# A change to a kernel

A Trainium2 kernel in raw Bass for eight cores. Each change is traced through the code before it is run; then its result is given, and at the end why.

## The inputs

From the reference program:

~~~python
D_MODEL = 1024
BATCH = 8
SEQ = 2048
DEPTH = 1
D_CONV = 1024
CONV_W = 3
N_HEADS = 16
HEAD_DIM = 64
N_KV = 4
GROUP = N_HEADS // N_KV
D_ATT = N_HEADS * HEAD_DIM
D_KV = N_KV * HEAD_DIM
CMP_LEN = 32
CMP_STRIDE = 16
CMP_HID = 128
SLC_LEN = 64
N_SEL = 8
WINDOW = 512
Q_BLOCK = 64
N_MIXERS = 2
NORM_EPS = 1e-6
SPLITS = (D_CONV, D_CONV, D_CONV, D_CONV,
          D_ATT,
          D_KV, D_KV, D_KV, D_KV, D_KV, D_KV,
          3 * N_HEADS,
          D_ATT,
          N_MIXERS * D_MODEL)
N_IN = 4 * D_CONV + 2 * D_ATT + 6 * D_KV + 3 * N_HEADS + N_MIXERS * D_MODEL
def setup_inputs(seed: int = 0) -> dict:
    key = jax.random.key(seed)
    ks = jax.random.split(key, 16)
    nrm = lambda k, shape, scale: jax.random.normal(k, shape, jnp.float32) * scale
    return {
        "x": nrm(ks[0], (BATCH, SEQ, D_MODEL), 1.0),
        "norm_w": 1.0 + nrm(ks[1], (DEPTH, D_MODEL), 0.02),
        "w_in": nrm(ks[2], (DEPTH, D_MODEL, N_IN), D_MODEL ** -0.5),
        "conv_w": nrm(ks[3], (DEPTH, CONV_W, D_CONV), CONV_W ** -0.5),
        "conv_b": nrm(ks[4], (DEPTH, D_CONV), 0.02),
        "cmp_pe_k": nrm(ks[5], (DEPTH, CMP_LEN, HEAD_DIM), 0.1),
        "cmp_pe_v": nrm(ks[6], (DEPTH, CMP_LEN, HEAD_DIM), 0.1),
        "cmp_w1_k": nrm(ks[7], (DEPTH, CMP_LEN * HEAD_DIM, CMP_HID), (CMP_LEN * HEAD_DIM) ** -0.5),
        "cmp_w2_k": nrm(ks[8], (DEPTH, CMP_HID, HEAD_DIM), CMP_HID ** -0.5),
        "cmp_w1_v": nrm(ks[9], (DEPTH, CMP_LEN * HEAD_DIM, CMP_HID), (CMP_LEN * HEAD_DIM) ** -0.5),
        "cmp_w2_v": nrm(ks[10], (DEPTH, CMP_HID, HEAD_DIM), CMP_HID ** -0.5),
        "w_proj_a": nrm(ks[11], (DEPTH, D_CONV, D_MODEL), D_CONV ** -0.5),
        "w_proj_b": nrm(ks[12], (DEPTH, D_ATT, D_MODEL), D_ATT ** -0.5),
        "w_out": nrm(ks[13], (DEPTH, D_MODEL, D_MODEL), D_MODEL ** -0.5),
        "final_norm_w": 1.0 + nrm(ks[14], (D_MODEL,), 0.02),
    }
~~~

## The kernel

This version passes the check below. Parts that the changes do not touch are left out, as marked.

~~~python
from collections import namedtuple
import ml_dtypes
import numpy as np
import concourse.bass as bass
import concourse.mybir as mybir
from concourse.bass_utils import run_bass_kernel_spmd
F32 = mybir.dt.float32
BF16 = mybir.dt.bfloat16
AF = mybir.ActivationFunctionType
ALU = mybir.AluOpType
D = 1024
T = 2048
NH = 16
NG = 4
HD = 64
NEG = -30000.0
EPS = 1e-6
O_HA, O_B, O_C, O_ZA, O_Q = 0, 1024, 2048, 3072, 4096
O_KC, O_VC, O_KS, O_VS, O_KW, O_VW = 5120, 5376, 5632, 5888, 6144, 6400
O_GN, O_ZB, O_GM = 6656, 6704, 7728
NCMP = 127
def _bf16r(x):
    u = np.ascontiguousarray(x, dtype=np.float32).view(np.uint32).astype(np.uint64)
    r = ((u + 0x7FFF + ((u >> 16) & 1)) >> 16) << 16
    return (r & 0xFFFFFFFF).astype(np.uint32).view(np.float32)
def _consts():
    c = {}
    c["ident"] = np.eye(128, dtype=np.float32)
    k = np.arange(128)[:, None]
    t = np.arange(128)[None, :]
    c["tri"] = np.stack([np.where(k <= t, 0.0, NEG), np.where(k > t, 0.0, NEG)], 1).astype(np.float32)
    tt = np.arange(T)
    key = np.arange(T)
    alk = np.stack([np.ones(T), np.ones(T), 64.0 * (key // 64), 64.0 * (key // 64), key % 64, key % 64, 64.0 * (key // 64), key % 64]).astype(np.float32)
    E = NEG * (key[None, :] // 64 == np.arange(32)[:, None]).astype(np.float32)
    c["kaug_s"] = np.concatenate([alk, np.zeros((24, T), np.float32), E], 0)
    c["kaug_w"] = np.concatenate([alk, np.zeros((24, T), np.float32)], 0)
    pc = 16 * np.arange(NCMP) + 31
    alc = np.stack([np.ones(NCMP), np.ones(NCMP), 64.0 * (pc // 64), 64.0 * (pc // 64), pc % 64, pc % 64, 64.0 * (pc // 64), pc % 64]).astype(np.float32)
    blk = np.arange(NCMP)[None, :]
    row = np.arange(32)[:, None]
    kc = np.stack([np.concatenate([alc, np.zeros((24, NCMP)), NEG * (blk == 32 * tg - 1 + row)], 0) for tg in range(4)], 1)
    c["kaug_c"] = np.tile(kc[:, :, None, :], (1, 1, NG, 1)).reshape(64, 4, NG * NCMP).astype(np.float32)
    newest = (tt - 31) // 16
    c["stair"] = (newest[None, :] < 32 * (tt[None, :] // 512) - 1 + row).astype(np.float32)
    slopes = np.exp2(-8.0 * np.arange(1, NH + 1, dtype=np.float64) / NH).astype(np.float32)
    qal = np.zeros((8, NH, T), np.float32)
# ... lines 48 to 54 left out
        qal[0, h], qal[1, h] = ahi, alo
        qal[2, h], qal[3, h], qal[4, h], qal[5, h] = shi, slo, shi, slo
        qal[6, h], qal[7, h] = slo2, slo2
# ... lines 58 to 62 left out
    vcc = np.concatenate([np.ones((NCMP, 1), np.float32), ov], 1)
    c["vcc"] = np.tile(vcc[:, None, :], (1, NG, 1))
# ... lines 65 to 67 left out
    F = np.where(forced, 100.0, np.where(j <= cur, 0.0, -100.0)).astype(np.float32)
    c["fimp"] = np.ascontiguousarray(F.reshape(16, 128, 32).transpose(1, 0, 2))
    return {n: np.ascontiguousarray(a).astype(ml_dtypes.bfloat16) for n, a in c.items()}
_CONST_SHAPES = {"ident": [128, 128], "tri": [128, 2, 128], "kaug_s": [64, T], "kaug_w": [32, T],
                 "kaug_c": [64, 4, NG * NCMP], "stair": [32, T], "qal": [8, NH, T], "vcc": [NCMP, NG, 33],
                 "fimp": [128, 16, 32]}
_IN_SHAPES = {"x": [T, D], "nw_b": [128, D], "conv_wT": [128, 8, 3], "conv_bT": [128, 8],
              "w_att": [14, 128, 8, 256], "w_conv": [8, 4, 128, 8, 128], "w_tail": [4, 4, 128, 8, 256], "w_gn": [128, 8, 48],
              "wo": [2, 128, 8, 512], "pe_k": [128, 16, 2], "pe_v": [128, 16, 2], "w1k": [128, 16, 128], "w1v": [128, 16, 128],
              "w2k": [128, 64], "w2v": [128, 64], "fnw_b": [128, D]}
NX = 10
JOB_BANKS = 3
# ... lines 80 to 82 left out
CONV_UNITS = [0, 2, 2, 3, 0, 2, 2, 3, 0, 2, 2, 3, 1, 3, 3, 4]
CONV_KINDS = "hcab"
WA_BLOCKS = ["KC", "VC", ("Q", 0), ("KV", 0), ("Z", 0)]
for _g in range(1, NG):
    WA_BLOCKS += [("KV", _g), ("Q", _g), ("Z", _g)]
def _plan_steps():
    segs, n, c, w = {}, 0, 0, 0
    held = {}
    def step(seg, kind, G, hl, rs, first, last, acc):
        nonlocal n
        tg = G % 4
        pieces, off = [], 0
# ... lines 95 to 101 left out
        if last:
            held[acc] = (kind, c if kind == "c" else w)
    def compressed(seg, G, hl, acc):
        nonlocal c
        step(seg, "c", G, hl, (0,), True, True, acc)
        c += 1
    def add(seg, kind, G, hl, banks, nxt=None):
        nonlocal w
        acc = w % 2
        for pos, rs in enumerate(banks):
            step(seg, kind, G, hl, rs, pos == 0, pos == len(banks) - 1, acc)
            if nxt is not None and pos == (0 if len(banks) == 3 else 2):
                compressed(seg, nxt, hl, 1 - acc)
        w += 1
    for hl in range(4):
        compressed(-1, 0, hl, hl % 2)
    for G in range(16):
        tg = G % 4
        for hl in range(4):
            add(G, "w", G, hl, [(-1,), (0,), (-4, 1), (-3, 2), (-2, 3)] if tg else [(0,), (1, 3), (2,)])
        for hl in range(4):
            add(G, "s", G, hl, [(r,) for r in range(-4 * tg, 1)] + [(1, 3), (2,)], G + 1 if G < 15 else None)
    return segs
def _parts(kind):
    return 4 if kind == "n" else 8
def _plan_jobs(segs):
    by_seg = {-2: [], -1: [(kind, 0, tg) for tg in range(4) for kind in "KV"]}
    for tg in range(4):
# ... lines 130 to 132 left out
    for G in range(16):
        g, tg = G // 4, G % 4
# ... lines 135 to 161 left out
        for pos, (kind, a, b) in enumerate(by_seg[seg]):
# ... lines 163 to 170 left out
SEGS = _plan_steps()
STEPS = [s for seg in sorted(SEGS) for s in SEGS[seg]]
N_STEPS = len(STEPS)
JOBS, QUOTA = _plan_jobs(SEGS)
FRONT = [j for j in JOBS if j.seg == -2]
DENSE = [j for j in JOBS if j.seg > -2]
JOB = {(j.kind, j.a, j.b): j for j in JOBS}
TAPS = {}
for _j in DENSE:
    if _j.kind == "c":
        for _k in range(3):
            TAPS.setdefault(min(_j.n + 1 + _k, JOB["b", _j.a, _j.b].n), []).append((_j, _k))
TAIL = [(half, cp, 2 * half + i, 2 * cp + e) for half in range(2) for cp in range(4) for i in range(2) for e in range(2)]
SEG_END = {seg: SEGS[seg][-1].n + 1 for seg in SEGS}
def build_nc():
    nc = bass.Bass("TRN2", target_bir_lowering=False)
    dr = {}
    for n, s in list(_IN_SHAPES.items()) + list(_CONST_SHAPES.items()):
        dr[n] = nc.dram_tensor(n, s, BF16 if n in _CONST_SHAPES else F32, kind="ExternalInput").ap()
    out_d = nc.dram_tensor("out", [T, D], F32, kind="ExternalOutput").ap()
    a_d = nc.dram_tensor("scr_a", [8, 128, T], BF16, kind="Internal").ap().rearrange("k p t -> p k t")
    b_d = nc.dram_tensor("scr_b", [8, 128, T], BF16, kind="Internal").ap().rearrange("k p t -> p k t")
# ... lines 193 to 195 left out
    PS = [nc.alloc_psum_tensor("psb%d" % i, [128, 512], F32) for i in range(8)]
    psbf = lambda i: PS[i][:, :].bitcast(BF16)
    total = 212000 // 32 * 32
    arena = nc.alloc_sbuf_tensor("s_arena", [128, total // 4], F32)
    base = nc.sbuf_base - total
    place = {"at": 0, "end": total}
    def ar(n, shp, dt):
        size = -(-int(np.prod(shp[1:])) * (4 if dt == F32 else 2) // 32) * 32
        t = nc.alloc_sbuf_tensor_at("s_" + n, shp, dt, offset=base + place["at"])
        place["at"] += size
        assert place["at"] <= place["end"], (n, place["at"], place["end"])
        return t
    hT = ar("hT", [128, 8, T], BF16)
    ident = ar("ident", [128, 128], BF16)
    cwT = ar("cwT", [128, 8, 3], F32)
    cbT = ar("cbT", [128, 8], F32)
    stat = ar("stat", [128, 112], F32)
    at_KS = place["at"]
    KSs = [ar("KS%d" % i, [128, T], BF16) for i in range(2)]
    KWs = [ar("KW%d" % i, [96, T], BF16) for i in range(2)]
    at_Q = place["at"]
    Q = ar("Q", [128, 4, T], BF16)
    at_V = place["at"]
    V2s = [ar("V2%d" % i, [128, 16, 2, 65], BF16) for i in range(2)]
# ... lines 220 to 222 left out
    at_u = place["at"]
    u = ar("u", [128, 2 + T], F32)
    at_M1 = place["at"]
    tri = ar("tri", [128, 2, 128], BF16)
    gates = ar("gates", [128, 16, 48], F32)
    KC = ar("KC", [128, 4, NG * NCMP], BF16)
    VC = ar("VC", [NCMP, NG, 97], BF16)
# ... lines 230 to 240 left out
    top8 = ar("top8", [128, 4, 8], F32)
    negws = [ar("negw%d" % i, [128, 4, 32], BF16) for i in range(2)]
    rsc = ar("rsc", [128, 8], F32)
    at_M1_end = place["at"]
    at_M2 = place["at"]
    O_sts = [ar("O_st%d" % i, [128, 3, 4, 4, 65], F32) for i in range(2)]
    zsil = [ar("zsil%d" % i, [128, 4, 256], F32) for i in range(2)]
# ... lines 248 to 266 left out
    wgn = ar("wgn", [128, 8, 48], BF16)
# ... lines 268 to 272 left out
    xns = [nc.alloc_sbuf_tensor_at("s_xn%d" % i, [128, D], BF16, offset=base + at_u + 2048 * i) for i in range(4)]
    def wslot(n, off, shp):
        return nc.alloc_sbuf_tensor_at("s_" + n, shp, BF16, offset=base + off)
    at_wa = at_V + 2 * 4160
# ... lines 277 to 287 left out
    fnw = ar("fnw", [128, D], F32)
# ... lines 289 to 293 left out
    wt = [wslot("wt%d" % i, off, [128, 8, 256]) for i, off in enumerate(tail_at)]
    tas, tbs, mixs = [a0, a1], [b0, b1], [mix0, mix1]
    sem = nc.alloc_semaphore
    l_id, l_cst, l_kcvc, l_aug, l_cw1, l_gn, l_nw, l_fnw = [sem("ld_" + n) for n in ("ident", "cst", "kcvc", "kaug", "w1", "wgn", "nw", "fnw")]
    l_x = [sem("ld_x%d" % i) for i in range(NX)]
    l_q = [sem("ld_qaug%d" % i) for i in range(4)]
    l_wa = [sem("ld_wa%d" % i) for i in range(4)]
# ... lines 301 to 306 left out
    t_a = [sem("st_a%d" % i) for i in range(3)]
    t_b = [sem("st_b%d" % i) for i in range(2)]
    t_out = [sem("st_out%d" % i) for i in range(2)]
    s_zero, s_cw = sem("zero_rows"), sem("conv_w_half")
    s_ms, s_rt, s_rs, s_xn, s_xT, s_hTe, s_hTo = [sem(n) for n in ("meansq", "rms", "rrms", "xn", "xT", "hT_even", "hT_odd")]
    s_gn, s_gat = sem("gn_mm"), sem("gates")
    s_job = sem("dense_mm")
    s_kce, s_kco, s_q, s_k, s_v = [sem(n) for n in ("kcvc_even", "kcvc_odd", "Q", "KSKW", "V2")]
    s_zt, s_zs, s_nq, s_oT = [sem(n) for n in ("z_tanh", "zsil", "Qsel", "obT")]
    s_has, s_u, s_y0, s_y1, s_y2, s_st, s_sz, s_yb, s_oa = [sem(n) for n in ("has", "u", "y_tap2", "y_tap1", "y_tap0", "sz_tanh", "sz", "y_gate", "out_a")]
    s_pb, s_pbe, s_cm, s_hid, s_c2, s_kcv = [sem(n) for n in ("pebias_mm", "pebias", "cmp_mm", "cmp_hid", "cmp2_mm", "KCVC")]
    s_S, s_exp, s_pv, s_O = [sem(n) for n in ("scores", "exp", "pv", "O_unit")]
# ... lines 319 to 325 left out
    def wa_last_job(i):
        name = WA_BLOCKS[i]
        if name == "KC":
            return JOB["kc", 1, 3]
        if name == "VC":
            return JOB["kc", 3, 3]
        kind, g = name
        return {"Q": JOB["Q", 4 * g + 3, 1], "KV": JOB["V", g, 3]}.get(kind) or JOB["z", 4 * g + 3, 1]
    def tcols(tg):
        return slice(tg * 512, (tg + 1) * 512)
    def read_out(j):
        return {"kc": (s_kce, 2 * j.i + 2), "Q": (s_q, 2 * j.i + 2), "K": (s_k, 2 * j.i + 2),
                "V": (s_v, j.i + 1), "z": (s_zs, j.i + 1), "n": (s_nq, 4 * j.i + 4), "o": (s_oT, j.i + 1),
                "h": (s_has, j.i + 1), "c": (s_u, j.i + 1), "a": (s_sz, j.i + 1), "b": (s_yb, j.i + 1)}[j.kind]
    def pe_transpose_x(tt):
        tensor.wait_ge(s_xn, tt + 1)
        if tt >= 2:
            tensor.wait_ge((s_hTe, s_hTo)[tt % 2], tt // 2)
        pv = psbf(tt % 2)
        for k in range(8):
            mm = tensor.transpose(pv[:, k * 128:(k + 1) * 128], xns[tt % 4][:, k * 128:(k + 1) * 128], ident[:, :])
        mm.then_inc(s_xT, 1)
# ... lines 348 to 362 left out
                    tensor.wait_ge(l_wa[slot], 16 * wa_at["Q", j.a // 4][1])
# ... lines 364 to 420 left out
        for tt in range(4):
            pe_transpose_x(tt)
        dense = pe_dense(FRONT, 4)
        for tg in range(4):
# ... lines 425 to 434 left out
    def pe_gates():
        tensor.wait_ge(l_gn, 16)
        for tt in range(16):
            for k in range(8):
                mm = tensor.matmul(PS[6 + tt // 8][:, (tt % 8) * 48:(tt % 8 + 1) * 48], hT[:, k, tt * 128:(tt + 1) * 128],
                                   wgn[:, k, :], start=(k == 0), stop=(k == 7))
            mm.then_inc(s_gn, 1)
    def pe_compress(dense):
        pe_gates()
        tensor.wait_ge(l_cw1, 16 * 6)
        tensor.wait_ge(s_kce, 32)
        tensor.wait_ge(s_kco, 32)
        tensor.wait_ge(s_q, 12)
        for which, (w1, pe_) in enumerate(((w1k, pek), (w1v, pev))):
# ... lines 449 to 451 left out
        def second(e):
            tensor.wait_ge(s_hid, e + 1)
            if e >= 2:
                tensor.wait_ge(s_kcv, e - 1)
            if e % 2 == 0:
                tensor.matmul(PS[2][0:64, 0:NCMP], w2k[:, :], hids[0][:, 0:NCMP], start=True, stop=True).then_inc(s_c2, 1)
            else:
                tensor.matmul(PS[3][0:NCMP, 0:64], hids[1][:, 0:NCMP], w2v[:, :], start=True, stop=True).then_inc(s_c2, 1)
        for e in range(8):
            src, w1 = ((kcTs, w1k), (vcTs, w1v))[e % 2]
# ... lines 462 to 472 left out
    def pe_scores(s):
        bank, q0 = PS[s.n % 3], s.tg * 512
        if s.kind == "c":
            m = 32 * s.tg + 31
            mm = tensor.matmul(bank[0:m, :], KC[:, s.tg, s.g * NCMP:s.g * NCMP + m], Q[:, s.hl, q0:q0 + 512], start=True, stop=True)
        else:
            if s.kind == "s" and s.first:
                tensor.wait_ge(s_nq, 4 * s.G + s.hl + 1)
            K, rows = (KSs[s.g % 2], 128) if s.kind == "s" else (KWs[s.g % 2], 96)
            for p in s.pieces:
                up = p.r >= 0
                lo = s.kind == "w" and 0 <= p.r + 4 <= 3
                c1 = p.off + 128 * (p.hi - p.lo + 1)
                mm = tensor.matmul(bank[:, p.off:c1], K[0:rows, p.kt * 128:(p.kt + 1) * 128],
                                   Q[0:rows, s.hl, q0 + 128 * p.lo:q0 + 128 * (p.hi + 1)], start=True, stop=not (up or lo))
                if up:
                    mm = tensor.matmul(bank[:, p.off:p.off + 128], ident[:, :], tri[:, 0, :], start=False, stop=True)
                if lo:
                    mm = tensor.matmul(bank[:, c1 - 128:c1], ident[:, :], tri[:, 1, :], start=False, stop=True)
        mm.then_inc(s_S, 1)
    def pe_pv(s):
        tensor.wait_ge(s_exp, s.n + 1)
        P, acc = Pbs[s.n % 4], PS[3 + s.acc]
        if s.before:
            kind, i = s.before
            if kind == "c":
                tensor.wait_ge(s_ci, i + 1)
            else:
                tensor.wait_ge(s_O, i + 1)
        if s.kind == "c":
            m = 32 * s.tg + 31
            for i in range(4):
                mm = tensor.matmul(acc[:, i * 97:(i + 1) * 97], P[0:m, i * 128:(i + 1) * 128], VC[0:m, s.g, :], start=True, stop=True)
        else:
            vb = 0 if s.kind == "s" else 1
            for p in s.pieces:
                for i in range(p.lo, p.hi + 1):
                    at = p.off + 128 * (i - p.lo)
                    mm = tensor.matmul(acc[:, i * 65:(i + 1) * 65], P[:, at:at + 128], V2s[s.g % 2][:, p.kt, vb, :],
                                       start=(s.first and p.off == 0 and i == p.lo), stop=(s.last and i == p.hi), skip_group_check=True)
        mm.then_inc(s_pv, 1)
    def pe_attention(dense):
        tensor.wait_ge(s_kcv, 8)
        tensor.wait_ge(l_kcvc, 16 * 2)
        tensor.wait_ge(l_cst, 16 * 4)
        tensor.wait_ge(l_aug, 16 * 4)
        tensor.wait_ge(s_zero, 4)
        tensor.wait_ge(s_pbe, 2)
        tensor.wait_ge(s_q, 12)
        tensor.wait_ge(l_q[0], 16 * 2)
        for s in STEPS:
            if s.G < 15 and s.kind == "w" and s.first and s.hl == 0:
                tensor.wait_ge(l_q[(s.G + 1) % 4], 16 * 2 * ((s.G + 1) // 4 + 1))
                tensor.wait_ge(s_q, 4 * (s.G + 2))
            if s.kind == "w" and s.first and s.hl == 0:
                tensor.wait_ge(s_k, 8 * s.g + 2 * s.tg + 2)
                tensor.wait_ge(s_v, 4 * s.g + s.tg + 1)
            pe_scores(s)
            for _ in range(QUOTA[s.n] - (16 if s.n == 0 else 0)):
# ... lines 532 to 536 left out
    def tail_bank(m):
        return (m % 64) % 6
    def out_banks(tt):
        return ((6, 7), (0, 1), (2, 3), (4, 5))[tt % 4]
    def pe_out(tt):
# ... lines 542 to 546 left out
        if tt == 0:
            tensor.wait_ge(l_wo, 16 * 2)
            tensor.wait_ge(s_oT, 16)
        if tt >= 4:
            tensor.wait_ge(s_xadd, 2 * (tt - 3))
# ... lines 552 to 562 left out
        for it, (half, cp, tg, c) in enumerate(TAIL):
# ... lines 564 to 591 left out
    def act_square(tt):
        scalar.wait_ge(l_x[tt % NX], 16 * (tt // NX + 1))
        scalar.activation(junk[:, :], xts[tt % NX][:, :], AF.Square, scale=1.0 / 32, accum_out=stat[:, tt:tt + 1]).then_inc(s_ms, 1)
        scalar.wait_ge(s_ms, tt + 1)
        scalar.activation(stat[:, 16 + tt:17 + tt], stat[:, tt:tt + 1], AF.Sqrt, bias=EPS).then_inc(s_rt, 1)
    def act_hT(tt):
        scalar.wait_ge(s_xT, tt + 1)
        scalar.copy(hT[:, :, tt * 128:(tt + 1) * 128], psbf(0).rearrange("p (k t) -> p k t", k=8)).then_inc(s_hTe, 1)
    def act_job(j):
        if j.kind in ("K", "V", "n", "o", "c", "b"):
# ... lines 602 to 626 left out
        for tt in range(4):
# ... lines 628 to 635 left out
        for tg in range(4):
# ... lines 637 to 647 left out
    def act_gates():
        for hf in range(2):
            scalar.wait_ge(s_gn, 8 * hf + 8)
            scalar.activation(gates[:, 8 * hf:8 * hf + 8, :], PS[6 + hf][:, 0:384].rearrange("p (t c) -> p t c", t=8),
                              AF.Sigmoid).then_inc(s_gat, 1)
    def act_compress():
        act_gates()
        for which in range(2):
            scalar.wait_ge(s_pb, which + 1)
            scalar.copy(stat[:, 48 + which:49 + which], PS[4 + which][:, 0:1]).then_inc(s_pbe, 1)
        scalar.wait_ge(s_pbe, 2)
        for e in range(8):
            scalar.wait_ge(s_cm, e + 1)
            if e >= 2:
                scalar.wait_ge(s_c2, e - 1)
            scalar.activation(hids[e % 2][:, 0:NCMP], PS[e % 2][:, 0:NCMP], AF.Silu, bias=stat[:, 48 + e % 2:49 + e % 2]).then_inc(s_hid, 1)
# ... lines 664 to 681 left out
        def mean_square(tt):
            scalar.wait_ge(s_xadd, 2 * tt + 2)
            scalar.activation(junk2[:, :], xr[tt % 4][:, :], AF.Square, scale=1.0 / 32, accum_out=stat[:, 50 + tt:51 + tt]).then_inc(s_fs, 1)
            scalar.wait_ge(s_fs, tt + 1)
            scalar.activation(stat[:, 70 + tt:71 + tt], stat[:, 50 + tt:51 + tt], AF.Sqrt, bias=EPS).then_inc(s_fq, 1)
# ... lines 687 to 697 left out
    def dve_xn(tt):
        vector.wait_ge(s_rt, tt + 1)
        vector.reciprocal(stat[:, 32 + tt:33 + tt], stat[:, 16 + tt:17 + tt]).then_inc(s_rs, 1)
        vector.wait_ge(s_rs, tt + 1)
        if tt >= 4:
            vector.wait_ge(s_xT, tt - 3)
        vector.scalar_tensor_tensor(out=xns[tt % 4][:, :], in0=xts[tt % NX][:, :], scalar=stat[:, 32 + tt:33 + tt],
                                    in1=nwb[:, :], op0=ALU.mult, op1=ALU.mult).then_inc(s_xn, 1)
    def dve_job(j):
        if j.kind == "Q":
            return
        if j.kind == "z":
            vector.wait_ge(s_zt, j.i + 1)
            if j.a >= 2:
                vector.wait_ge(s_ob, 4 * (j.a - 1))
            vector.scalar_tensor_tensor(out=zsil[j.a % 2][:, 2 * j.b:2 * j.b + 2, :], in0=zth[j.i % 2].rearrange("p (i c) -> p i c", i=2),
                                        scalar=1.0, in1=PS[j.slot][:, :].rearrange("p (i c) -> p i c", i=2),
                                        op0=ALU.add, op1=ALU.mult).then_inc(s_zs, 1)
            return
        if j.kind == "h":
# ... lines 718 to 729 left out
        elif j.kind == "K":
            vector.tensor_copy(KSs[j.a % 2][0:64, tcols(j.b)], PS[j.slot][0:64, :]).then_inc(s_k, 1)
            vector.tensor_copy(KWs[j.a % 2][0:64, tcols(j.b)], PS[j.slot][64:128, :]).then_inc(s_k, 1)
        elif j.kind == "V":
            vector.tensor_copy(V2s[j.a % 2][:, 4 * j.b:4 * j.b + 4, :, 0:64],
                               PS[j.slot][:, :].rearrange("p (i b d) -> p i b d", i=4, b=2)).then_inc(s_v, 1)
        elif j.kind == "n":
            for hl in range(4):
                vector.tensor_copy(Q[96:128, hl, tcols(j.a % 4)], psbf(j.slot)[0:32, 0:512]).then_inc(s_nq, 1)
        elif j.kind == "o":
            dve_obt(j.a, j.slot)
        elif j.kind == "c":
# ... lines 742 to 750 left out
            if j.i >= 3:
                vector.wait_ge(t_a[j.i % 3], 16 * (j.i // 3))
            vector.tensor_tensor(oas[j.i % 3][:, :], y[p][:, :], sz[p][:, :], op=ALU.mult).then_inc(s_oa, 1)
    def dve_tap(j, k):
        o, ct, p = 2 + j.b * 512, j.a, j.i % 2
        if k == 0:
            vector.wait_ge(s_u, j.i + 1)
            if j.i >= 2:
                vector.wait_ge(s_oa, j.i - 1)
            vector.tensor_scalar(y[p][:, :], u[:, o:o + 512], cwT[:, ct, 2:3], cbT[:, ct:ct + 1], op0=ALU.mult, op1=ALU.add).then_inc(s_y0, 1)
        elif k == 1:
            vector.wait_ge(s_y0, j.i + 1)
            vector.scalar_tensor_tensor(out=y[p][:, :], in0=u[:, o - 1:o + 511], scalar=cwT[:, ct, 1:2], in1=y[p][:, :],
                                        op0=ALU.mult, op1=ALU.add).then_inc(s_y1, 1)
        else:
            vector.wait_ge(s_y1, j.i + 1)
            vector.scalar_tensor_tensor(out=y[p][:, :], in0=u[:, o - 2:o + 510], scalar=cwT[:, ct, 0:1], in1=y[p][:, :],
                                        op0=ALU.mult, op1=ALU.add).then_inc(s_y2, 1)
    def dve_obt(G, slot):
        if G >= 2:
            vector.wait_ge(t_b[G % 2], 16 * (G // 2))
        vector.tensor_copy(obs[G % 2][:, :, :], psbf(slot).rearrange("p (j t) -> p j t", j=2)).then_inc(s_oT, 1)
    def dve_hT(tt):
        vector.wait_ge(s_xT, tt + 1)
        vector.tensor_copy(hT[:, :, tt * 128:(tt + 1) * 128], psbf(1).rearrange("p (k t) -> p k t", k=8)).then_inc(s_hTo, 1)
    def dve_front():
        vector.wait_ge(l_nw, 16)
        for tt in range(6):
            dve_xn(tt)
# ... lines 780 to 782 left out
        for tg in range(4):
# ... lines 784 to 792 left out
    def dve_compress():
        vector.wait_ge(l_kcvc, 16 * 2)
        for g in range(NG):
            vector.wait_ge(s_c2, 2 * g + 1)
            vector.tensor_copy(KC[0:64, :, g * NCMP:(g + 1) * NCMP],
                               PS[2][0:64, 0:NCMP].unsqueeze(1).to_broadcast([64, 4, NCMP])).then_inc(s_kcv, 1)
            vector.wait_ge(s_c2, 2 * g + 2)
            vector.tensor_copy(VC[:, g, 0:64], PS[3][0:NCMP, 0:64]).then_inc(s_kcv, 1)
    def dve_cmp(s):
        c, acc = s.c, PS[3 + s.acc][:, 0:388].rearrange("p (i c) -> p i c", i=4)
        vector.wait_ge(s_pv, s.n + 1)
        if s.G >= 3:
            vector.wait_ge(s_pr, 4 * (s.G - 2))
        vector.tensor_copy(O_sts[s.G % 3][:, 0, :, s.hl, :], acc[:, :, 0:65]).then_inc(s_oc, 1)
        vector.tensor_scalar(rsc[:, 0:4], acc[:, :, 64], 1e-30, None, op0=ALU.max).then_inc(s_r1, 1)
        vector.wait_ge(s_r1, c + 1)
        vector.reciprocal(rsc[:, 4:8], rsc[:, 0:4]).then_inc(s_r2, 1)
        vector.wait_ge(s_r2, c + 1)
        share = rsc[:, 4:8].unsqueeze(2).to_broadcast([128, 4, 32])
        dst = impacc if s.hl == 0 else impt
        vector.tensor_tensor(dst[:, :, :], acc[:, :, 65:97], share, op=ALU.mult).then_inc(s_ci, 1)
        if s.hl:
            vector.wait_ge(s_ci, c + 1)
            if s.hl > 1:
                vector.wait_ge(s_im, 3 * s.G + s.hl - 1)
            vector.tensor_tensor(impacc[:, :, :], impacc[:, :, :], impt[:, :, :], op=ALU.add).then_inc(s_im, 1)
        if s.hl == 3:
            vector.wait_ge(s_im, 3 * s.G + 3)
            vector.tensor_tensor(impm[:, :, :], impacc[:, :, :], fimp[:, 4 * s.tg:4 * s.tg + 4, :], op=ALU.add).then_inc(s_impm, 1)
            vector.wait_ge(s_impm, s.G + 1)
            for i in range(4):
                vector.max(top8[:, i, :], impm[:, i, :]).then_inc(s_top, 1)
            vector.wait_ge(s_top, 4 * s.G + 4)
            vector.tensor_tensor(negws[s.G % 2][:, :, :], impm[:, :, :], top8[:, :, 7:8].to_broadcast([128, 4, 32]),
                                 op=ALU.is_lt).then_inc(s_sel, 1)
    def dve_unit(s):
        vector.wait_ge(s_pv, s.n + 1)
        if s.G >= 3:
            vector.wait_ge(s_pr, 4 * (s.G - 2))
        O_st = O_sts[s.G % 3]
        vector.tensor_copy(O_st[:, 1 if s.kind == "s" else 2, :, s.hl, :],
                           PS[3 + s.acc][:, 0:260].rearrange("p (i c) -> p i c", i=4)).then_inc(s_O, 1)
        if s.kind == "s" and s.hl == 3:
            vector.wait_ge(s_O, s.w + 1)
            vector.wait_ge(s_oc, 4 * s.G + 4)
            vector.tensor_scalar(coef[:, :, :, :], O_st[:, :, :, :, 64], 1e-30, None, op0=ALU.max).then_inc(s_cf1, 1)
            vector.wait_ge(s_cf1, s.G + 1)
            if s.G:
                vector.wait_ge(s_pr, 4 * s.G)
            vector.reciprocal(coef2[:, :, :, :], coef[:, :, :, :]).then_inc(s_cf2, 1)
            vector.wait_ge(s_cf2, s.G + 1)
            vector.tensor_tensor(coef2[:, :, :, :], coef2[:, :, :, :],
                                 gates[:, 4 * s.tg:4 * s.tg + 4, 12 * s.g:12 * s.g + 12].rearrange("p i (h b) -> p b i h", b=3),
                                 op=ALU.mult).then_inc(s_cf3, 1)
    def dve_attention():
        vector.wait_ge(l_cst, 16 * 4)
        vector.tensor_scalar(cwT[:, :, :], cwT[:, :, :], 0.5, None, op0=ALU.mult).then_inc(s_cw, 1)
        vector.tensor_scalar(cbT[:, :], cbT[:, :], 0.5, None, op0=ALU.mult).then_inc(s_cw, 1)
        vector.wait_ge(s_gat, 2)
        vector.tensor_scalar(gates[:, :, :], gates[:, :, :], 0.5, None, op0=ALU.mult).then_inc(s_cw, 1)
        vector.wait_ge(s_cw, 3)
        vector.memset(u[:, 0:2], 0.0).then_inc(s_cw, 1)
        vector.wait_ge(s_cw, 4)
        pos = 0
        for n in range(2, N_STEPS + 2):
# ... lines 858 to 862 left out
                dve_cmp(s)
            elif s.last:
                dve_unit(s)
            for j, k in TAPS.get(n, ()):
                dve_tap(j, k)
        for j in DENSE[pos:]:
            dve_job(j)
    def dve_residual(tt):
        banks = out_banks(tt)
        vector.wait_ge(s_po, tt + 1)
        vector.wait_ge(l_xr[tt % 4], 16 * (tt // 4 + 1))
        for hf in range(2):
            cols = slice(hf * 512, (hf + 1) * 512)
            vector.tensor_tensor(xr[tt % 4][:, cols], PS[banks[hf]][:, :], xr[tt % 4][:, cols], op=ALU.add).then_inc(s_xadd, 1)
    def dve_final(tt):
        vector.wait_ge(s_fq, tt + 1)
        vector.reciprocal(stat[:, 90 + tt:91 + tt], stat[:, 70 + tt:71 + tt]).then_inc(s_fr, 1)
        vector.wait_ge(s_fr, tt + 1)
        vector.wait_ge(s_xadd, 2 * tt + 2)
        if tt >= 2:
            vector.wait_ge(t_out[tt % 2], 16 * (tt // 2))
        if tt == 0:
            vector.wait_ge(l_fnw, 16)
        vector.scalar_tensor_tensor(out=os_[tt % 2][:, :], in0=xr[tt % 4][:, :], scalar=stat[:, 90 + tt:91 + tt], in1=fnw[:, :],
                                    op0=ALU.mult, op1=ALU.mult).then_inc(s_fo, 1)
    def dve_tail():
        for it, (half, cp, tg, c) in enumerate(TAIL):
# ... lines 890 to 910 left out
    def load_wa(i):
        if i >= 4:
            gpsimd.wait_ge(s_job, wa_last_job(i - 4).k + 1)
        gpsimd.dma_start(out=wa[i % 4][:, :, :], in_=dr["w_att"][i]).then_inc(l_wa[i % 4], 16)
    def load_conv(ct):
        for i, kind in enumerate(CONV_KINDS):
            s = 4 * (ct % 2) + i
            if ct >= 2:
                gpsimd.wait_ge(s_job, JOB[kind, ct - 2, 3].k + 1)
            gpsimd.dma_start(out=wc[s][:, :, :], in_=dr["w_conv"][ct, i]).then_inc(l_wc[s], 16)
    def load_tail(i):
        gpsimd.dma_start(out=wt[i][:, :, :], in_=dr["w_tail"][i // 4, i % 4]).then_inc(l_wt[i], 16)
    def pool_front():
        gpsimd.wait_ge(l_x[0], 16)
        for i in range(3):
            load_wa(i)
        gpsimd.memset(Q[64:96, 0:2, :], 0.0).then_inc(s_zero, 1)
        gpsimd.memset(Q[64:96, 2:4, :], 0.0).then_inc(s_zero, 1)
        for i, V2 in enumerate(V2s):
            gpsimd.wait_ge(s_zero, 2 + i)
            gpsimd.memset(V2[:, :, :, 64:65], 1.0).then_inc(s_zero, 1)
        gpsimd.wait_ge(s_xn, 8)
        gpsimd.dma_start(out=wgn[:, :, :], in_=dr["w_gn"]).then_inc(l_gn, 16)
        for tile, name in ((pek, "pe_k"), (pev, "pe_v"), (w1k, "w1k"), (w1v, "w1v"), (w2k, "w2k"), (w2v, "w2v")):
            gpsimd.dma_start(out=tile[...], in_=dr[name]).then_inc(l_cw1, 16)
        load_wa(3)
        load_conv(0)
        gpsimd.wait_ge(s_zero, 4)
    def pool_combine(G):
        O_st, tg = O_sts[G % 3], G % 4
        gpsimd.wait_ge(s_cf3, G + 1)
        for i in range(4):
            n = 4 * G + i
            if n:
                gpsimd.wait_ge(s_o2, n)
            gpsimd.tensor_tensor(prod[:, :, :, :], O_st[:, :, i, :, 0:64],
                                 coef2[:, :, i, :].unsqueeze(3).to_broadcast([128, 3, 4, 64]), op=ALU.mult).then_inc(s_pr, 1)
            gpsimd.wait_ge(s_pr, n + 1)
            if n:
                gpsimd.wait_ge(s_ob, n)
            gpsimd.tensor_tensor(o4[:, :], prod[:, 0, :, :].rearrange("p h d -> p (h d)"),
                                 prod[:, 1, :, :].rearrange("p h d -> p (h d)"), op=ALU.add).then_inc(s_o1, 1)
            gpsimd.wait_ge(s_o1, n + 1)
            gpsimd.tensor_tensor(o4[:, :], o4[:, :], prod[:, 2, :, :].rearrange("p h d -> p (h d)"), op=ALU.add).then_inc(s_o2, 1)
            gpsimd.wait_ge(s_o2, n + 1)
            gpsimd.wait_ge(s_zs, 2 * G + i // 2 + 1)
            if G:
                gpsimd.wait_ge(s_job, JOB["o", G - 1, 0].k + 1)
            gpsimd.tensor_tensor(obts[i][:, :], o4[:, :], zsil[G % 2][:, i, :], op=ALU.mult).then_inc(s_ob, 1)
    def pool_attention():
        for G in range(16):
# ... lines 962 to 976 left out
            if G == 12:
                gpsimd.wait_ge(s_pv, SEG_END[11])
                for i in range(5):
                    load_tail(i)
            if G == 13:
                gpsimd.wait_ge(s_job, JOB["Q", 15, 1].k + 1)
                load_tail(5)
        gpsimd.wait_ge(s_job, JOB["b", 6, 3].k + 1)
        load_tail(7)
        gpsimd.wait_ge(s_job, JOB["z", 15, 1].k + 1)
        load_tail(6)
        pool_combine(15)
        gpsimd.wait_ge(s_job, JOB["b", 7, 3].k + 1)
        gpsimd.wait_ge(s_S, N_STEPS)
        gpsimd.wait_ge(s_pv, N_STEPS)
        gpsimd.wait_ge(s_ob, 64)
        for i in range(8, 16):
            load_tail(i)
        for hf in range(2):
            gpsimd.dma_start(out=wos[hf][:, :, :], in_=dr["wo"][hf]).then_inc(l_wo, 16)
    def sp_qaug(G):
        s = G % 4
        if G >= 4:
            sync.wait_ge(s_S, SEG_END[G - 4])
        sync.dma_start(out=Q[96:128, :, tcols(s)], in_=dr["stair"][:, tcols(s)].unsqueeze(1).to_broadcast([32, 4, 512])).then_inc(l_q[s], 16)
        sync.dma_start(out=Q[64:72, :, tcols(s)], in_=dr["qal"][:, 4 * (G // 4):4 * (G // 4) + 4, tcols(s)]).then_inc(l_q[s], 16)
    def sp_front():
        def load_x(tt):
            if tt >= NX:
                sync.wait_ge(s_xn, tt - NX + 1)
            sync.dma_start(out=xts[tt % NX][:, :], in_=xv[tt]).then_inc(l_x[tt % NX], 16)
        sync.dma_start(out=ident[:, :], in_=dr["ident"]).then_inc(l_id, 16)
        load_x(0)
        sync.dma_start(out=nwb[:, :], in_=dr["nw_b"]).then_inc(l_nw, 16)
        for tt in range(1, 5):
            load_x(tt)
        sync.dma_start(out=tri[:, :, :], in_=dr["tri"]).then_inc(l_cst, 16)
        sync.dma_start(out=fimp[:, :, :], in_=dr["fimp"]).then_inc(l_cst, 16)
        sync.dma_start(out=cwT[:, :, :], in_=dr["conv_wT"]).then_inc(l_cst, 16)
        sync.dma_start(out=cbT[:, :], in_=dr["conv_bT"]).then_inc(l_cst, 16)
        for tt in range(5, 16):
            load_x(tt)
        sync.dma_start(out=KC[64:128, :, :], in_=dr["kaug_c"]).then_inc(l_kcvc, 16)
        sync.dma_start(out=VC[:, :, 64:97], in_=dr["vcc"]).then_inc(l_kcvc, 16)
        sync.wait_ge(s_zero, 2)
        sp_qaug(0)
        for i in range(2):
            sync.dma_start(out=KWs[i][64:96, :], in_=dr["kaug_w"]).then_inc(l_aug, 16)
            sync.dma_start(out=KSs[i][64:128, :], in_=dr["kaug_s"]).then_inc(l_aug, 16)
        for G in range(1, 3):
            sp_qaug(G)
    def sp_attention():
        for G in range(16):
            if G + 3 < 16:
                sp_qaug(G + 3)
            for j in DENSE:
                if j.seg == G and j.kind == "b":
                    sync.wait_ge(s_oa, j.i + 1)
                    sync.dma_start(out=a_d[:, j.a, tcols(j.b)], in_=oas[j.i % 3][:, :]).then_inc(t_a[j.i % 3], 16)
                    if j.i == 28:
                        sync.wait_ge(s_pr, 60)
# ... lines 1038 to 1041 left out
    def sp_store_b(G):
        sync.wait_ge(s_oT, G + 1)
        sync.dma_start(out=b_d[:, 2 * (G // 4):2 * (G // 4) + 2, tcols(G % 4)], in_=obs[G % 2][:, :, :]).then_inc(t_b[G % 2], 16)
    def sp_load_b(tg):
        sync.wait_ge(t_b[tg % 2], 16 * (6 + tg // 2 + 1))
        if tg >= 2:
            sync.wait_ge(s_pt, 8 * tg + 40)
        sync.dma_start(out=tbs[tg % 2][:, :, :], in_=b_d[:, :, tcols(tg)]).then_inc(l_b[tg % 2], 16)
    def sp_load_a(tg):
        for i in range(3):
            sync.wait_ge(t_a[i], 16 * len(range(i, 29 if tg == 0 else 32, 3)))
        if tg >= 2:
            sync.wait_ge(s_pt, 8 * tg + 40)
        sync.dma_start(out=tas[tg % 2][:, :, :], in_=a_d[:, :, tcols(tg)]).then_inc(l_a[tg % 2], 16)
    def sp_tail():
        def load_x(tt):
            if tt >= 4:
                sync.wait_ge(s_fo, tt - 3)
            sync.dma_start(out=xr[tt % 4][:, :], in_=xv[tt]).then_inc(l_xr[tt % 4], 16)
        def store(tt):
            sync.wait_ge(s_fo, tt + 1)
            sync.dma_start(out=ov[tt], in_=os_[tt % 2][:, :]).then_inc(t_out[tt % 2], 16)
# ... lines 1064 to 1072 left out
        for tt in range(4):
            load_x(tt)
        sp_store_b(15)
        for tg in range(2, 4):
            sp_load_a(tg)
            sp_load_b(tg)
        for tt in range(16):
# ... lines 1080 to 1091 left out
_NC_CACHE = {}
# ... lines 1093 to 1096 left out
    def block(w, c0, n):
        return w[:, c0:c0 + n].reshape(-1, 128, n).transpose(1, 0, 2)
    def attention_block(name):
        if name == "KC":
            return block(w_in, O_KC, 256)
        if name == "VC":
            return block(w_in, O_VC, 256)
        kind, g = name
        if kind == "KV":
            return np.concatenate([block(w_in, off + 64 * g, 64) for off in (O_KS, O_KW, O_VS, O_VW)], 2)
        return block(w_in, (O_Q if kind == "Q" else O_ZB) + 256 * g, 256)
    def bias(pe):
        pe = np.asarray(pe).T.reshape(64, 16, 2).transpose(2, 0, 1).reshape(128, 16)
        return f(np.repeat(pe[:, :, None], 2, axis=2))
# ... lines 1111 to 1142 left out
~~~

## The check

Each version is built for the chip and then run in the instruction-level simulator with its race detector on. The run must end, and the outputs must be finite and agree with the reference within bounds. A version can fail by a data race, a semaphore race, a deadlock, NaN or inf, wrong values, a read of memory that it has not written, or a refusal by the build. The simulator fills memory that was never written with NaN and refuses most reads of bytes that still belong to an earlier tile.

## Change 1, to the kernel above

~~~diff
--- before.py
+++ after.py
@@ -28,19 +28,23 @@
     c["ident"] = np.eye(128, dtype=np.float32)
     k = np.arange(128)[:, None]
     t = np.arange(128)[None, :]
-    c["tri"] = np.stack([np.where(k <= t, 0.0, NEG), np.where(k > t, 0.0, NEG)], 1).astype(np.float32)
+    c["tri"] = np.concatenate([np.where(k > t, 0.0, NEG), np.where(k <= t, 0.0, NEG)[:, 96:]], 1).astype(np.float32)
     tt = np.arange(T)
     key = np.arange(T)
     alk = np.stack([np.ones(T), np.ones(T), 64.0 * (key // 64), 64.0 * (key // 64), key % 64, key % 64, 64.0 * (key // 64), key % 64]).astype(np.float32)
     E = NEG * (key[None, :] // 64 == np.arange(32)[:, None]).astype(np.float32)
-    c["kaug_s"] = np.concatenate([alk, np.zeros((24, T), np.float32), E], 0)
-    c["kaug_w"] = np.concatenate([alk, np.zeros((24, T), np.float32)], 0)
+    run, within = (tt % 128) // 4, (tt % 128) % 4
+    j = np.arange(24)[:, None]
+    c["qup"] = np.where(run == j, -np.exp2(55.0 - 38.0 * within), 0.0)
+    upk = np.where(run > j, np.exp2(72.0), np.where((run == j) & (within > 0), np.exp2(38.0 * within - 80.0), 0.0))
+    c["kaug_s"] = np.concatenate([E, alk, upk], 0)
+    c["kaug_w"] = np.concatenate([np.zeros((32, T), np.float32), alk, upk], 0)
     pc = 16 * np.arange(NCMP) + 31
     alc = np.stack([np.ones(NCMP), np.ones(NCMP), 64.0 * (pc // 64), 64.0 * (pc // 64), pc % 64, pc % 64, 64.0 * (pc // 64), pc % 64]).astype(np.float32)
     blk = np.arange(NCMP)[None, :]
     row = np.arange(32)[:, None]
-    kc = np.stack([np.concatenate([alc, np.zeros((24, NCMP)), NEG * (blk == 32 * tg - 1 + row)], 0) for tg in range(4)], 1)
-    c["kaug_c"] = np.tile(kc[:, :, None, :], (1, 1, NG, 1)).reshape(64, 4, NG * NCMP).astype(np.float32)
+    kc = np.stack([np.concatenate([NEG * (blk == 32 * tg - 1 + row), alc], 0) for tg in range(4)], 1)
+    c["kaug_c"] = np.tile(kc[:, :, None, :], (1, 1, NG, 1)).reshape(40, 4, NG * NCMP).astype(np.float32)
     newest = (tt - 31) // 16
     c["stair"] = (newest[None, :] < 32 * (tt[None, :] // 512) - 1 + row).astype(np.float32)
     slopes = np.exp2(-8.0 * np.arange(1, NH + 1, dtype=np.float64) / NH).astype(np.float32)
@@ -68,8 +72,8 @@
     F = np.where(forced, 100.0, np.where(j <= cur, 0.0, -100.0)).astype(np.float32)
     c["fimp"] = np.ascontiguousarray(F.reshape(16, 128, 32).transpose(1, 0, 2))
     return {n: np.ascontiguousarray(a).astype(ml_dtypes.bfloat16) for n, a in c.items()}
-_CONST_SHAPES = {"ident": [128, 128], "tri": [128, 2, 128], "kaug_s": [64, T], "kaug_w": [32, T],
-                 "kaug_c": [64, 4, NG * NCMP], "stair": [32, T], "qal": [8, NH, T], "vcc": [NCMP, NG, 33],
+_CONST_SHAPES = {"ident": [128, 128], "tri": [128, 160], "qup": [24, T], "kaug_s": [64, T], "kaug_w": [64, T],
+                 "kaug_c": [40, 4, NG * NCMP], "stair": [32, T], "qal": [8, NH, T], "vcc": [NCMP, NG, 33],
                  "fimp": [128, 16, 32]}
 _IN_SHAPES = {"x": [T, D], "nw_b": [128, D], "conv_wT": [128, 8, 3], "conv_bT": [128, 8],
               "w_att": [14, 128, 8, 256], "w_conv": [8, 4, 128, 8, 128], "w_tail": [4, 4, 128, 8, 256], "w_gn": [128, 8, 48],
@@ -212,7 +216,7 @@
     stat = ar("stat", [128, 112], F32)
     at_KS = place["at"]
     KSs = [ar("KS%d" % i, [128, T], BF16) for i in range(2)]
-    KWs = [ar("KW%d" % i, [96, T], BF16) for i in range(2)]
+    KWs = [ar("KW%d" % i, [128, T], BF16) for i in range(2)]
     at_Q = place["at"]
     Q = ar("Q", [128, 4, T], BF16)
     at_V = place["at"]
@@ -223,7 +227,7 @@
     at_u = place["at"]
     u = ar("u", [128, 2 + T], F32)
     at_M1 = place["at"]
-    tri = ar("tri", [128, 2, 128], BF16)
+    tri = ar("tri", [128, 160], BF16)
     gates = ar("gates", [128, 16, 48], F32)
     KC = ar("KC", [128, 4, NG * NCMP], BF16)
     VC = ar("VC", [NCMP, NG, 97], BF16)
@@ -294,7 +298,8 @@
     wt = [wslot("wt%d" % i, off, [128, 8, 256]) for i, off in enumerate(tail_at)]
     tas, tbs, mixs = [a0, a1], [b0, b1], [mix0, mix1]
     sem = nc.alloc_semaphore
-    l_id, l_cst, l_kcvc, l_aug, l_cw1, l_gn, l_nw, l_fnw = [sem("ld_" + n) for n in ("ident", "cst", "kcvc", "kaug", "w1", "wgn", "nw", "fnw")]
+    l_id, l_cst, l_kcvc, l_aug, l_cw1, l_gn, l_nw, l_fnw, l_up = [
+        sem("ld_" + n) for n in ("ident", "cst", "kcvc", "kaug", "w1", "wgn", "nw", "fnw", "qup")]
     l_x = [sem("ld_x%d" % i) for i in range(NX)]
     l_q = [sem("ld_qaug%d" % i) for i in range(4)]
     l_wa = [sem("ld_wa%d" % i) for i in range(4)]
@@ -307,7 +312,7 @@
     t_a = [sem("st_a%d" % i) for i in range(3)]
     t_b = [sem("st_b%d" % i) for i in range(2)]
     t_out = [sem("st_out%d" % i) for i in range(2)]
-    s_zero, s_cw = sem("zero_rows"), sem("conv_w_half")
+    s_ones, s_cw = sem("V_ones"), sem("conv_w_half")
     s_ms, s_rt, s_rs, s_xn, s_xT, s_hTe, s_hTo = [sem(n) for n in ("meansq", "rms", "rrms", "xn", "xT", "hT_even", "hT_odd")]
     s_gn, s_gat = sem("gn_mm"), sem("gates")
     s_job = sem("dense_mm")
@@ -474,21 +479,23 @@
         bank, q0 = PS[s.n % 3], s.tg * 512
         if s.kind == "c":
             m = 32 * s.tg + 31
-            mm = tensor.matmul(bank[0:m, :], KC[:, s.tg, s.g * NCMP:s.g * NCMP + m], Q[:, s.hl, q0:q0 + 512], start=True, stop=True)
+            mm = tensor.matmul(bank[0:m, :], KC[0:104, s.tg, s.g * NCMP:s.g * NCMP + m], Q[0:104, s.hl, q0:q0 + 512], start=True, stop=True)
         else:
             if s.kind == "s" and s.first:
                 tensor.wait_ge(s_nq, 4 * s.G + s.hl + 1)
-            K, rows = (KSs[s.g % 2], 128) if s.kind == "s" else (KWs[s.g % 2], 96)
+            K = KSs[s.g % 2] if s.kind == "s" else KWs[s.g % 2]
             for p in s.pieces:
+                k0, lo = p.kt * 128, s.kind == "w" and 0 <= p.r + 4 <= 3
+                c0, c1, t0, t1 = p.off, p.off + 128 * (p.hi - p.lo + 1), q0 + 128 * p.lo, q0 + 128 * (p.hi + 1)
                 up = p.r >= 0
-                lo = s.kind == "w" and 0 <= p.r + 4 <= 3
-                c1 = p.off + 128 * (p.hi - p.lo + 1)
-                mm = tensor.matmul(bank[:, p.off:c1], K[0:rows, p.kt * 128:(p.kt + 1) * 128],
-                                   Q[0:rows, s.hl, q0 + 128 * p.lo:q0 + 128 * (p.hi + 1)], start=True, stop=not (up or lo))
+                d = 128 if up else 0
+                if t1 > t0 + d:
+                    mm = tensor.matmul(bank[:, c0 + d:c1], K[0:104, k0:k0 + 128], Q[0:104, s.hl, t0 + d:t1], start=True, stop=not lo)
                 if up:
-                    mm = tensor.matmul(bank[:, p.off:p.off + 128], ident[:, :], tri[:, 0, :], start=False, stop=True)
+                    tensor.matmul(bank[:, c0:c0 + 128], K[:, k0:k0 + 128], Q[:, s.hl, t0:t0 + 128], start=True, stop=False)
+                    mm = tensor.matmul(bank[:, c0 + 96:c0 + 128], ident[:, :], tri[:, 128:160], start=False, stop=True)
                 if lo:
-                    mm = tensor.matmul(bank[:, c1 - 128:c1], ident[:, :], tri[:, 1, :], start=False, stop=True)
+                    mm = tensor.matmul(bank[:, c1 - 128:c1], ident[:, :], tri[:, 0:128], start=False, stop=True)
         mm.then_inc(s_S, 1)
     def pe_pv(s):
         tensor.wait_ge(s_exp, s.n + 1)
@@ -516,7 +523,8 @@
         tensor.wait_ge(l_kcvc, 16 * 2)
         tensor.wait_ge(l_cst, 16 * 4)
         tensor.wait_ge(l_aug, 16 * 4)
-        tensor.wait_ge(s_zero, 4)
+        tensor.wait_ge(s_ones, 2)
+        tensor.wait_ge(l_up, 16)
         tensor.wait_ge(s_pbe, 2)
         tensor.wait_ge(s_q, 12)
         tensor.wait_ge(l_q[0], 16 * 2)
@@ -735,7 +743,7 @@
                                PS[j.slot][:, :].rearrange("p (i b d) -> p i b d", i=4, b=2)).then_inc(s_v, 1)
         elif j.kind == "n":
             for hl in range(4):
-                vector.tensor_copy(Q[96:128, hl, tcols(j.a % 4)], psbf(j.slot)[0:32, 0:512]).then_inc(s_nq, 1)
+                vector.tensor_copy(Q[64:96, hl, tcols(j.a % 4)], psbf(j.slot)[0:32, 0:512]).then_inc(s_nq, 1)
         elif j.kind == "o":
             dve_obt(j.a, j.slot)
         elif j.kind == "c":
@@ -924,18 +932,14 @@
         gpsimd.wait_ge(l_x[0], 16)
         for i in range(3):
             load_wa(i)
-        gpsimd.memset(Q[64:96, 0:2, :], 0.0).then_inc(s_zero, 1)
-        gpsimd.memset(Q[64:96, 2:4, :], 0.0).then_inc(s_zero, 1)
-        for i, V2 in enumerate(V2s):
-            gpsimd.wait_ge(s_zero, 2 + i)
-            gpsimd.memset(V2[:, :, :, 64:65], 1.0).then_inc(s_zero, 1)
+        for V2 in V2s:
+            gpsimd.memset(V2[:, :, :, 64:65], 1.0).then_inc(s_ones, 1)
         gpsimd.wait_ge(s_xn, 8)
         gpsimd.dma_start(out=wgn[:, :, :], in_=dr["w_gn"]).then_inc(l_gn, 16)
         for tile, name in ((pek, "pe_k"), (pev, "pe_v"), (w1k, "w1k"), (w1v, "w1v"), (w2k, "w2k"), (w2v, "w2v")):
             gpsimd.dma_start(out=tile[...], in_=dr[name]).then_inc(l_cw1, 16)
         load_wa(3)
         load_conv(0)
-        gpsimd.wait_ge(s_zero, 4)
     def pool_combine(G):
         O_st, tg = O_sts[G % 3], G % 4
         gpsimd.wait_ge(s_cf3, G + 1)
@@ -998,8 +1002,8 @@
         s = G % 4
         if G >= 4:
             sync.wait_ge(s_S, SEG_END[G - 4])
-        sync.dma_start(out=Q[96:128, :, tcols(s)], in_=dr["stair"][:, tcols(s)].unsqueeze(1).to_broadcast([32, 4, 512])).then_inc(l_q[s], 16)
-        sync.dma_start(out=Q[64:72, :, tcols(s)], in_=dr["qal"][:, 4 * (G // 4):4 * (G // 4) + 4, tcols(s)]).then_inc(l_q[s], 16)
+        sync.dma_start(out=Q[64:96, :, tcols(s)], in_=dr["stair"][:, tcols(s)].unsqueeze(1).to_broadcast([32, 4, 512])).then_inc(l_q[s], 16)
+        sync.dma_start(out=Q[96:104, :, tcols(s)], in_=dr["qal"][:, 4 * (G // 4):4 * (G // 4) + 4, tcols(s)]).then_inc(l_q[s], 16)
     def sp_front():
         def load_x(tt):
             if tt >= NX:
@@ -1010,18 +1014,18 @@
         sync.dma_start(out=nwb[:, :], in_=dr["nw_b"]).then_inc(l_nw, 16)
         for tt in range(1, 5):
             load_x(tt)
-        sync.dma_start(out=tri[:, :, :], in_=dr["tri"]).then_inc(l_cst, 16)
+        sync.dma_start(out=tri[:, :], in_=dr["tri"]).then_inc(l_cst, 16)
         sync.dma_start(out=fimp[:, :, :], in_=dr["fimp"]).then_inc(l_cst, 16)
         sync.dma_start(out=cwT[:, :, :], in_=dr["conv_wT"]).then_inc(l_cst, 16)
         sync.dma_start(out=cbT[:, :], in_=dr["conv_bT"]).then_inc(l_cst, 16)
         for tt in range(5, 16):
             load_x(tt)
-        sync.dma_start(out=KC[64:128, :, :], in_=dr["kaug_c"]).then_inc(l_kcvc, 16)
+        sync.dma_start(out=KC[64:104, :, :], in_=dr["kaug_c"]).then_inc(l_kcvc, 16)
         sync.dma_start(out=VC[:, :, 64:97], in_=dr["vcc"]).then_inc(l_kcvc, 16)
-        sync.wait_ge(s_zero, 2)
         sp_qaug(0)
+        sync.dma_start(out=Q[104:128, :, :], in_=dr["qup"].unsqueeze(1).to_broadcast([24, 4, T])).then_inc(l_up, 16)
         for i in range(2):
-            sync.dma_start(out=KWs[i][64:96, :], in_=dr["kaug_w"]).then_inc(l_aug, 16)
+            sync.dma_start(out=KWs[i][64:128, :], in_=dr["kaug_w"]).then_inc(l_aug, 16)
             sync.dma_start(out=KSs[i][64:128, :], in_=dr["kaug_s"]).then_inc(l_aug, 16)
         for G in range(1, 3):
             sp_qaug(G)
~~~

### Trace

1. The diff, hunk by hunk.
   - `_consts`: `tri` becomes [128,160], lower mask first and then the last 32 columns of the upper mask. `qup` [24,T] is new. `kaug_s` is E, alk, upk. `kaug_w` is 32 zero rows, alk, upk. `kaug_c` is 40 rows, stair block first.
   - `_CONST_SHAPES`, `KWs` (96 to 128 partitions) and `tri` follow those shapes.
   - Semaphores: `l_up` is new, and `s_zero` becomes `s_ones`.
   - `pe_scores`: `c` and `w` read rows 0:104. The diagonal blocks read 128 rows plus a 32-column `tri` matmul.
   - `pe_attention`: waits for `s_ones` 2 and `l_up` 16.
   - `dve_job` "n": writes `Q[64:96]` instead of `Q[96:128]`.
   - `pool_front`: the Q memsets and the `s_zero` waits go.
   - `sp_qaug`: stair goes to `Q[64:96]`, qal to `Q[96:104]`. `sp_front` loads `Q[104:128]`, the 64-row `KWs` part and `KC[64:104]`.

2. Do the new mask numbers work? For query t with run r and within w, only row j = r of `qup` is nonzero, -2^(55-38w).
   - Keys of a later run meet 2^72, giving -2^(127-38w): -2^127, -2^89, -2^51, -2^13 for w = 0..3. All are finite in fp32, and the smallest magnitude is 8192.
   - Keys of the same run with within v > 0 give -2^(38(v-w)-25): -8192 or stronger for v > w, 2^-25 at v = w, smaller below. Key v = 0 gives 0.
   - The factors are powers of two between 2^-59 and 2^72, exact in bf16.
   - Queries 96..127 have run 24 and up, so `qup` is 0 there, and `tri[:, 128:160]` is added over `c0 + 96:c0 + 128`.

   Mask values come out right.

3. Do the rows pair up? K and Q agree: 64:96 E or zero or the compressed stair block against stair or selection; 96:104 alk or alc against qal; 104:128 upk against qup. Non-diagonal matmuls stop at row 104, so upk's 2^72 does not reach them. A compressed step has only 104 rows in `KC`, all written: 0:64 by `dve_compress`, 64:104 by DMA. Correct pairing.

4. Does splitting the score matmul break PSUM accumulation? For r = 0 with a 512-column piece at off 0, d = 128: columns 128:512 get `start=True`, columns 0:128 get `start=True, stop=False`, then 96:128 get `start=False`. The Trainium skill's PSUM page says `first_mm` clears bits over the bank, not data, so the finished columns survive. The last matmul finds its bits set by the one just before it and adds. A 128-column piece (r = 3) skips the first matmul because t1 = t0 + 128, and `mm` is set by the tri matmul. `lo` needs r in -4..-1 while `up` needs r >= 0, so no piece has both. This holds.

5. Are all bytes written before use with the memsets gone? The old zeros covered `Q[72:96]`. Now 64:96 and 96:104 come from `sp_qaug` (`l_q`) and 104:128 from the `qup` DMA, with `tensor.wait_ge(l_up, 16)` ahead of the steps. `KWs[i][64:128]` counts in `l_aug`, still four DMAs, and the wait is 16*4. The V2 ones columns are two memsets, and `s_ones` 2 covers them. `sync.wait_ge(s_zero, 2)` only kept the DMAs behind the Q memsets, which are gone. Tile `tri` shrinks from 512 to 320 bytes, still a multiple of 32.

6. Are the operands legal? `Q[64:96]` from PSUM partitions 0:32 starts on a quadrant boundary. DMAs into partitions 96:104 and 104:128 address partitions by dim 0. The matmuls start at partition 0. Nothing here is refused by a rule the Trainium skill gives.

7. Who else reads the rows the "n" copy now writes? Before, `dve_job` "n" wrote `Q[96:128, hl, tcols(G%4)]`, and a window step read only `Q[0:96]` (`rows` = 96). Selective steps read all 128, but behind `tensor.wait_ge(s_nq, 4 * s.G + s.hl + 1)`. Now the copy writes `Q[64:96, hl, tcols(j.a % 4)]`, and the window step of the same G reads `Q[0:104, s.hl, ...]`, its diagonal block `Q[:, ...]`. The same bytes are met. `KWs` rows 64:96 are zero, so either content multiplies to zero, but the accesses still overlap.

8. Is there a wait between them? The guard tests `s.kind == "s" and s.first`; a `w` step never waits for `s_nq`. At the first window step of a G, PE waits for `l_q`, `s_q`, `s_k` and `s_v`, none of them raised by the "n" copy. The "n" copy follows the PE transposes of job n, so window matmuls issued earlier on PE are done by then. Window matmuls issued after job n are not held.

9. Do such window steps exist? `_plan_steps` puts the compressed steps of G+1 beside the selective units of G. The last one, hl 3, follows position 0 of 3 banks for tg = 0, or position 2 of 7, 11 or 15. `negws` for G+1 comes after the DVE chain `s_ci`, `s_im`, `s_impm`, `s_top`, `s_sel`. Then segment G+1 opens with 4 window units: 12 steps for tg = 0, 20 otherwise, before the first selective step needs `s_nq`. Job n has to fit into that stretch, or just before it.

10. Take G = 1: 20 window steps, five per hl. If job n ends on PE after window step 6, DVE copies hl 0..3 while PE goes on with hl 1, then 2 and 3. The copy for hl 3 writes `Q[64:96, 3, 512:1024]` and the hl 3 window matmuls read it. A later PE wait on `s_O` for a unit that DVE drains after the copy would order only the steps behind that wait; scores run ahead of it. A dense job reusing the bank would wait through `read_out`, but JOB_BANKS = 3 leaves jobs and steps in between. The exact place of n in `_plan_jobs` is left out, so the colliding step is not named; only n directly ahead of every selective unit, in all 16 groups, would avoid the overlap.

11. Other writers of these rows: `sp_qaug(G)` waits for `s_S` at `SEG_END[G-4]`, past all scores of G-4, so that reuse is ordered. The compressed read of stair precedes the n copy through `s_pv`, the `s_sel` chain and the job. Both close.

12. Forecast: masks, layout, PSUM groups and loads hold. The selection rows have moved inside the range that window matmuls read, and no printed wait joins `s_nq` to a `w` step. The race detector should report DVE's write of `Q[64:96]` against PE's window read. The remaining doubt is the unseen job order.

Verdict before the run: it fails with a data race (chance of passing: 20 in 100).

### Result

The version failed with a data race.

~~~text
RaceCondition: Single-core race (core 0)
WRITE(s_Q_52) without proper synchronization with prior op READ(s_Q_52) which is PE instruction #880, but this WRITE is only synchronized with PE instructions through #879.
Prior Instruction I-1217 :  PE Matmult out=[dt.float32@psb0_set+128:[[512, 128], [1, 128]]] in=[dt.bfloat16@s_Q_52_set+6528:[[8192, 104], [1, 128]], dt.bfloat16@s_KW0_50_set+256:[[2048, 104], [1, 128]]] start_tensor_calc=True stop_tensor_calc=True tile_size=(128, 128) tile_position=(0, 0) 
Current Instruction I-15353 : DVE TensorCopy out=[dt.bfloat16@s_Q_52_set+530432:[[8192, 32], [1, 512]]] in=[dt.bfloat16@psb6_set:[[1024, 32], [1, 512]]]  update:S[Qsel]++1
~~~

## Trying a fix

Steps 7 to 10 found this fault. DVE's write at 530432 is `Q[64:96, 3, 0:512]`; PE #880 reads `Q[0:104, 3, 384:512]` with KW0 at 256, a window score. DVE covers PE only through #879. Window scores after job n need `s_nq`.

~~~diff
--- before.py
+++ after.py
@@ -187,4 +187,5 @@
 TAIL = [(half, cp, 2 * half + i, 2 * cp + e) for half in range(2) for cp in range(4) for i in range(2) for e in range(2)]
 SEG_END = {seg: SEGS[seg][-1].n + 1 for seg in SEGS}
+NQ_STEP = {j.a: j.n for j in DENSE if j.kind == "n"}
 def build_nc():
     nc = bass.Bass("TRN2", target_bir_lowering=False)
@@ -482,5 +483,5 @@
             mm = tensor.matmul(bank[0:m, :], KC[0:104, s.tg, s.g * NCMP:s.g * NCMP + m], Q[0:104, s.hl, q0:q0 + 512], start=True, stop=True)
         else:
-            if s.kind == "s" and s.first:
+            if (s.kind == "s" and s.first) or (s.kind == "w" and NQ_STEP[s.G] < s.n):
                 tensor.wait_ge(s_nq, 4 * s.G + s.hl + 1)
             K = KSs[s.g % 2] if s.kind == "s" else KWs[s.g % 2]
~~~

A window score issued after job n now waits for its head's copy; one issued before it precedes the copy through PE order and `s_job`. All 16 groups are covered wherever n falls. The risk is a deadlock if `j.n` is not the step in which job n's last part is issued, since the planner is left out; the `TAPS` arithmetic makes that reading likely. Masks and PSUM groups could still hide a second fault. Chance of passing: 77 in 100.

The patched version passed the check.

The patched version passed, so the race is gone and no wait deadlocked; it was not run on a chip. The patch cures the ordering and leaves the new layout whole. It gives up the overlap of window scores after job n with that head's copy. The try reads `j.n` as the step of job n's last part and takes DVE's `s_job` wait as given; both rest on left-out lines, and the pass agrees with them without showing where n stands in each group.

## Why change 1 failed

The rule, from the message: a write and a read of the same bytes by two engines must be ordered by a wait, whichever comes first, and whatever the bytes are multiplied by.

Before the change the window read stopped at row 96 and the copy began there, so window scores needed no `s_nq` wait; only the selective steps, which read all 128 rows, had one.

On a chip the values should survive (not run): `kaug_w` holds zeros in `KWs` rows 64:96, and stair and selection are both finite 0 or 1, so either product is zero.

The trace in hindsight. The forecast was right, by the right cause: steps 7 and 8 decided it.

Step 10 is too strong where it says "only n directly ahead of every selective unit, in all 16 groups, would avoid the overlap"; the pair is also ordered wherever PE, between job n and the window scores that follow it, waits for a count that DVE raises after the copy. A wait on `s_nq`, as in the patched version, is one such wait. Its G = 1 example was conditional; the message names a window step with tg 0, also the hl 3 copy against an hl 3 window read.

The place of job n rested on left-out `_plan_jobs`; the result settles that one collision exists. Recounting confirms the mask exponents, the 12 and 20 window steps, and the 512 and 320 bytes.

To carry over. When a layout change moves late-written rows inside a range that other matmuls read, check that each such reader is ordered with the write, even where the other operand's rows are zero, because the detector compares bytes and not values.
